# A change to a kernel

A Trainium2 kernel in raw Bass for eight cores. Each change is traced through the code before it is run; then its result is given, and at the end why.

## The reference

~~~python
import math
import jax, jax.numpy as jnp
from jax import lax
import numpy as np
D_MODEL = 1024
BATCH = 4
SEQ = 4096
DEPTH = 1
D_MIX = D_MODEL
W_A = D_MIX // 2
W_B = D_MIX - W_A
CHUNK = 128
HEADS_A = 8
DH_A = W_A // HEADS_A
SPATIAL_INIT_STD = 0.02
S5_GROUP = 16
S5_GROUPS = W_B // S5_GROUP
S5_STATE = 64
DT_MIN = 1e-3
DT_MAX = 1e-1
N_EXPERT_GROUPS = 4
EXPERTS_PER_GROUP = 8
TOP_K = 2
D_EXPERT = 256
PLE_DIM = 256
EPS = 1e-6
kernel_name = "hymba_gmlp_s5_hmoe_block"
def rmsnorm(x, g):
    xf = x.astype(jnp.float32)
    y = xf * lax.rsqrt(jnp.mean(xf * xf, axis=-1, keepdims=True) + EPS)
    return (y * g.astype(jnp.float32)).astype(x.dtype)
def gmlp_mixer(u, v, sgu_gain, w_s, b_s):
    bsz, seq, _ = u.shape
    u = jax.nn.gelu(u)
    v = rmsnorm(jax.nn.gelu(v), sgu_gain)
    v = v.reshape(bsz, seq // CHUNK, CHUNK, HEADS_A, DH_A)
    mask = jnp.tril(jnp.ones((CHUNK, CHUNK), dtype=v.dtype))
    z = jnp.einsum('hts,bcshd->bcthd', w_s * mask, v) + b_s.T[None, None, :, :, None]
    return u * z.reshape(bsz, seq, W_A)
def s5_mixer(s, a_re, a_im, log_dt, b_re, b_im, c_re, c_im, d_skip, w_glu, b_glu):
    dtype = s.dtype
    f32 = jnp.float32
    bsz, seq, _ = s.shape
    sf = s.astype(f32)
    lam = lax.complex(a_re.astype(f32), a_im.astype(f32))
    dt = jnp.exp(log_dt.astype(f32))[:, None]
    a_bar = jnp.exp(lam * dt)
    b_mat = lax.complex(b_re.astype(f32), b_im.astype(f32))
    b_bar = ((a_bar - 1.0) / lam)[..., None] * b_mat
    ug = sf.reshape(bsz, seq, S5_GROUPS, S5_GROUP).astype(jnp.complex64)
    bu = jnp.einsum('gpc,bsgc->bsgp', b_bar, ug)
    a_seq = jnp.broadcast_to(a_bar, bu.shape)
    def combine(left, right):
        a_l, b_l = left
        a_r, b_r = right
        return a_r * a_l, a_r * b_l + b_r
    _, states = lax.associative_scan(combine, (a_seq, bu), axis=1)
    c_mat = lax.complex(c_re.astype(f32), c_im.astype(f32))
    y = jnp.einsum('gcp,bsgp->bsgc', c_mat, states).real.reshape(bsz, seq, W_B)
    y = jax.nn.gelu(y + d_skip.astype(f32) * sf)
    gl = y @ w_glu.astype(f32) + b_glu.astype(f32)
    out = gl[..., :W_B] * jax.nn.sigmoid(gl[..., W_B:])
    return out.astype(dtype)
def hier_moe(xn, w_coarse, b_coarse, w_fine, b_fine, w_gate_e, w_up_e, w_down_e):
    bsz, seq, d = xn.shape
    n = bsz * seq
    xt = xn.reshape(n, d)
    xf = xt.astype(jnp.float32)
    pc = jax.nn.softmax(xf @ w_coarse.astype(jnp.float32) + b_coarse.astype(jnp.float32), axis=-1)
    g_sel = jnp.argmax(pc, axis=-1)
    p_g = jnp.max(pc, axis=-1)
    lf_all = jnp.einsum('nd,gde->nge', xf, w_fine.astype(jnp.float32)) + b_fine.astype(jnp.float32)
    lf = jnp.take_along_axis(lf_all, g_sel[:, None, None], axis=1)[:, 0]
    pf = jax.nn.softmax(lf, axis=-1)
    top_v, top_i = lax.top_k(pf, TOP_K)
    top_w = top_v / jnp.sum(top_v, axis=-1, keepdims=True) * p_g[:, None]
    comb_e = jnp.sum(jax.nn.one_hot(top_i, EXPERTS_PER_GROUP, dtype=jnp.float32) * top_w[..., None], axis=1)
    comb = (jax.nn.one_hot(g_sel, N_EXPERT_GROUPS, dtype=jnp.float32)[:, :, None] * comb_e[:, None, :]).astype(xt.dtype)
    y = jnp.zeros((n, d), dtype=xt.dtype)
    for g in range(N_EXPERT_GROUPS):
        h = jax.nn.silu(jnp.einsum('nd,edf->nef', xt, w_gate_e[g])) * jnp.einsum('nd,edf->nef', xt, w_up_e[g])
        y = y + jnp.einsum('nef,efd->nd', h * comb[:, g, :, None], w_down_e[g])
    return y.reshape(bsz, seq, d)
def setup_inputs(seed: int = 0) -> dict:
    key = jax.random.key(seed)
    ks = iter(jax.random.split(key, 40))
    L, D = DEPTH, D_MODEL
    G, P, C = S5_GROUPS, S5_STATE, S5_GROUP
    NG, EPG, F = N_EXPERT_GROUPS, EXPERTS_PER_GROUP, D_EXPERT
    nrm = lambda shape, std: jax.random.normal(next(ks), shape, jnp.float32) * std
    gain = lambda shape: 1.0 + nrm(shape, 0.02)
    n_idx = jnp.arange(P, dtype=jnp.float32)
    return {
        "x": nrm((BATCH, SEQ, D), 1.0),
        "p": nrm((L, BATCH, SEQ, PLE_DIM), 1.0),
        "norm1": gain((L, D)),
        "w_in": nrm((L, D, 2 * W_A + W_B), D ** -0.5),
        "sgu_norm": gain((L, W_A)),
        "w_spatial": nrm((L, HEADS_A, CHUNK, CHUNK), SPATIAL_INIT_STD),
        "b_spatial": gain((L, HEADS_A, CHUNK)),
        "a_re": -0.5 + nrm((L, G, P), 0.01),
        "a_im": math.pi * n_idx[None, None, :] + nrm((L, G, P), 0.01),
        "log_dt": jax.random.uniform(next(ks), (L, G), jnp.float32, math.log(DT_MIN), math.log(DT_MAX)),
        "b_re": nrm((L, G, P, C), (2 * C) ** -0.5),
        "b_im": nrm((L, G, P, C), (2 * C) ** -0.5),
        "c_re": nrm((L, G, C, P), (2 * P) ** -0.5),
        "c_im": nrm((L, G, C, P), (2 * P) ** -0.5),
        "d_skip": nrm((L, W_B), 1.0),
        "w_glu": nrm((L, W_B, 2 * W_B), W_B ** -0.5),
        "b_glu": nrm((L, 2 * W_B), 0.02),
        "out_norm_a": gain((L, W_A)),
        "out_norm_b": gain((L, W_B)),
        "w_out": nrm((L, D_MIX, D), D_MIX ** -0.5),
        "norm2": gain((L, D)),
        "w_coarse": nrm((L, D, NG), D ** -0.5),
        "b_coarse": nrm((L, NG), 0.01),
        "w_fine": nrm((L, NG, D, EPG), D ** -0.5),
        "b_fine": nrm((L, NG, EPG), 0.01),
        "w_gate_e": nrm((L, NG, EPG, D, F), D ** -0.5),
        "w_up_e": nrm((L, NG, EPG, D, F), D ** -0.5),
        "w_down_e": nrm((L, NG, EPG, F, D), F ** -0.5),
        "norm3": gain((L, D)),
        "w_ple_gate": nrm((L, D, D), D ** -0.5),
        "w_ple_proj": nrm((L, PLE_DIM, D), PLE_DIM ** -0.5),
        "final_norm": gain((D,)),
    }
def reference(x, p, norm1, w_in, sgu_norm, w_spatial, b_spatial, a_re, a_im, log_dt,
              b_re, b_im, c_re, c_im, d_skip, w_glu, b_glu, out_norm_a, out_norm_b,
              w_out, norm2, w_coarse, b_coarse, w_fine, b_fine, w_gate_e, w_up_e,
              w_down_e, norm3, w_ple_gate, w_ple_proj, final_norm):
    h = x
    for i in range(DEPTH):
        hn = rmsnorm(h, norm1[i])
        proj = hn @ w_in[i]
        u = proj[..., :W_A]
        v = proj[..., W_A:2 * W_A]
        s = proj[..., 2 * W_A:]
        o_a = gmlp_mixer(u, v, sgu_norm[i], w_spatial[i], b_spatial[i])
        o_b = s5_mixer(s, a_re[i], a_im[i], log_dt[i], b_re[i], b_im[i], c_re[i], c_im[i],
                       d_skip[i], w_glu[i], b_glu[i])
        mix = jnp.concatenate([rmsnorm(o_a, out_norm_a[i]), rmsnorm(o_b, out_norm_b[i])], axis=-1)
        h = h + mix @ w_out[i]
        h = h + hier_moe(rmsnorm(h, norm2[i]), w_coarse[i], b_coarse[i], w_fine[i], b_fine[i],
                         w_gate_e[i], w_up_e[i], w_down_e[i])
        gate = jax.nn.sigmoid(rmsnorm(h, norm3[i]) @ w_ple_gate[i])
        h = h + gate * (p[i] @ w_ple_proj[i])
    return rmsnorm(h, final_norm)
~~~

## The kernel

This version passes the check below. Parts that the changes do not touch are left out, as marked.

~~~python
import math
import numpy as np
import ml_dtypes
from contextlib import ExitStack
import concourse.bass as bass
import concourse.mybir as mybir
from concourse.bass_utils import run_bass_kernel_spmd
F32 = mybir.dt.float32
BF16 = mybir.dt.bfloat16
I32 = mybir.dt.int32
AF = mybir.ActivationFunctionType
ALU = mybir.AluOpType
SAME_ENG_WAIT = True
N_DMA_SEMS = 124
DMA_CLS = {"hw": (0, 12), "sw": (12, 8), "w0": (20, 8), "wl": (28, 8), "gat": (36, 4), "sct": (40, 4), "out": (44, 8), "xgat": (52, 2), "xsct": (54, 2), "xwl": (56, 2)}
for _e in range(32):
    DMA_CLS[f"xg{_e}"] = (60 + 2 * _e, 1)
    DMA_CLS[f"xs{_e}"] = (61 + 2 * _e, 1)
NO_HALO = False
NE = 32
NB = 10
NBB = 7
NCOL = 152
NTAIL = 24
BASE = 16512
TOP = 229344
WSZ = 128 * 6144
EPS = 1e-6
NTOK = 2048
GELU = AF.Gelu_apprx_tanh
def _is_psum_key(k):
    if isinstance(k, tuple):
        k = k[0]
    return isinstance(k, str) and k.startswith("ps")
# ... lines 35 to 37 left out
    def __init__(self, ap, keys):
        self.ap = ap
        self.keys = tuple(keys) if isinstance(keys, (list, tuple)) else (keys,)
    def __getitem__(self, idx):
        return V(self.ap[idx], self.keys)
    def rk(self, *keys):
        return V(self.ap, keys)
    def re(self, pattern, **kw):
        return V(self.ap.rearrange(pattern, **kw), self.keys)
    def bc(self, shape):
        return V(self.ap.broadcast_to(list(shape)), self.keys)
    def us(self, d):
        return V(self.ap.unsqueeze(d), self.keys)
class Mem:
    def __init__(self, lo, hi):
        self.cur = lo
        self.hi = hi
    def take(self, shape, dtype):
        n = 4 if dtype in (F32, I32) else 2
        for d in shape[1:]:
            n *= d
        off = self.cur
        self.cur = off + (n + 31) // 32 * 32
        assert self.cur <= self.hi, (shape, self.cur, self.hi)
        return off
class Prog:
# ... lines 64 to 66 left out
        self.es = ExitStack()
# ... lines 68 to 76 left out
        self.last = {}
        self.dmas_since_barrier = []
    def tile(self, shape, dtype, key=None, es=None):
        self.uid += 1
        name = f"t{self.uid}"
        t = self.nc.alloc_sbuf_tensor_at(name, list(shape), dtype, offset=(es or self.mem).take(shape, dtype))
        return V(t[:], key or name)
    def ptile(self, shape, dtype, key=None, es=None):
        self.uid += 1
        name = f"p{self.uid}"
        t = (es or self.es).enter_context(self.nc.psum_tensor(name, list(shape), dtype))
        return V(t[:], key or name)
    def _s(self, k):
        s = self.st.get(k)
        if s is None:
            s = self.st[k] = {"w": [], "r": [], "war": [], "pw": [], "pr": [], "blk": None}
        if self.blk != s["blk"]:
            if self.blk is not None:
                s["pw"] = list(set(s["pw"] + s["w"]))
                s["pr"] = list(set(s["pr"] + s["r"] + s["war"]))
            s["blk"] = self.blk
        return s
    def add(self, eng, fn, reads=(), writes=(), pwrites=(), is_dma=False, extra_deps=(), cls=None):
        op = Op()
        op.eng = eng
        op.fn = fn
        op.signal = False
        op.seq = 0
        op.is_dma = is_dma
        op.idx = len(self.ops)
        op.blk = self.blk
        deps = set(extra_deps)
        for k in reads:
            s = self._s(k)
            deps.update(s["w"])
            deps.update(s["pw"])
            if _is_psum_key(k):
                for r_ in s["r"] + s["pr"]:
                    if self.ops[r_].eng != eng:
                        deps.add(r_)
            s["r"].append(op.idx)
        for k in writes:
            s = self._s(k)
            for part in ("r", "w", "war", "pr", "pw"):
                deps.update(s[part])
            s["w"] = [op.idx]
            s["r"] = []
            s["war"] = []
            if self.blk is None:
                s["pr"] = []
                s["pw"] = []
        for k in pwrites:
            s = self._s(k)
            if s["r"] or (self.blk is None and s["pr"]):
                s["war"] = list(set(s["r"] + s["w"]))
                s["r"] = []
                s["w"] = []
                if self.blk is None:
                    s["war"] = list(set(s["war"] + s["pr"] + s["pw"]))
                    s["pr"] = []
                    s["pw"] = []
            deps.update(s["pr"])
            deps.update(s["pw"])
            deps.update(s["war"])
            s["w"].append(op.idx)
        deps.discard(op.idx)
        if is_dma:
            cls = cls or ("sw" if eng == "pool" else "hw")
            base, cnt = DMA_CLS[cls]
            k = self.cls_n.get(cls, 0)
            self.cls_n[cls] = k + 1
            op.slot = base + k % cnt
            self.dma_uses[op.slot] += 1
            op.target = 16 * self.dma_uses[op.slot]
            if cls != "w0":
                self.dmas_since_barrier.append(op.idx)
        elif fn is not None:
            self.last[eng] = op.idx
        op.deps = deps
        self.ops.append(op)
        return op
    def barrier(self):
        deps = set(self.last.values()) | set(self.dmas_since_barrier)
        self.dmas_since_barrier = []
        for e in ("pe", "act", "dve", "pool", "sp"):
            self.add(e, None, extra_deps=deps)
        self.st = {k: v for k, v in self.st.items() if k in self.keep}
    def emit(self, final_wait_keys=()):
# ... lines 165 to 167 left out
        def skip_same(dop, op):
            return dop.eng == op.eng and (not op.is_dma) and (dop.eng == "pe" or not SAME_ENG_WAIT)
# ... lines 170 to 181 left out
        sems = {e: self.es.enter_context(nc.semaphore(f"sem_{e}")) for e in engs}
        dsem = [self.es.enter_context(nc.semaphore(f"dsem{i}")) for i in range(N_DMA_SEMS)]
        streams = {e: [op for op in ops if op.eng == e] for e in engs}
        def run(eng_name, eng):
            waited = {}
            def one(op):
# ... lines 188 to 205 left out
                for key, val in need.items():
                    if waited.get(key, 0) >= val:
                        continue
                    waited[key] = val
# ... lines 210 to 222 left out
            def note(op):
                nonlocal done_seq
                if op.is_dma:
                    done_dma[op.slot] = op.target
                elif op.signal:
                    done_seq = op.seq
# ... lines 229 to 261 left out
        with nc.Block() as block:
            @block.tensor
            def _(e):
                run("pe", e)
            @block.scalar
            def _(e):
                run("act", e)
            @block.vector
            def _(e):
                run("dve", e)
            @block.gpsimd
            def _(e):
                for most in (NTOK - 1, 2 * NTOK - 1):
                    self.bounds[most] = e.alloc_register(f"bound{most}")
                    e.reg_mov(self.bounds[most], most)
                run("pool", e)
            @block.sync
            def _(e):
                run("sp", e)
        self.es.close()
    def _rw(self, out, ins, pw):
        reads = []
        for x in ins:
            if isinstance(x, V):
                reads.extend(x.keys)
        if pw:
            return dict(reads=reads, pwrites=list(out.keys))
        return dict(reads=reads, writes=list(out.keys))
    @staticmethod
    def _a(x):
        return x.ap if isinstance(x, V) else x
    def tt(self, out, a, b, op, eng="dve", pw=False):
        self.add(eng, lambda e: e.tensor_tensor(out=out.ap, in0=a.ap, in1=b.ap, op=op), **self._rw(out, (a, b), pw))
    def ts(self, out, a, s1, op0, s2=None, op1=None, eng="dve", pw=False):
        kw = {}
        if op1 is not None:
            kw["op1"] = op1
        self.add(eng, lambda e: e.tensor_scalar(out=out.ap, in0=a.ap, scalar1=self._a(s1), scalar2=self._a(s2), op0=op0, **kw),
                 **self._rw(out, (a, s1, s2), pw))
    def stt(self, out, a, s, b, op0, op1, pw=False):
        self.add("dve", lambda e: e.scalar_tensor_tensor(out=out.ap, in0=a.ap, scalar=self._a(s), in1=b.ap, op0=op0, op1=op1),
                 **self._rw(out, (a, s, b), pw))
    def actf(self, out, a, func, scale=None, bias=None, accum=None, pw=False):
        kw = {}
        if scale is not None:
            kw["scale"] = self._a(scale)
        if bias is not None:
            kw["bias"] = self._a(bias)
        rw = self._rw(out, (a, scale, bias), pw)
        if accum is not None:
            kw["accum_out"] = accum.ap
            rw.setdefault("writes", [])
            rw["writes"] = list(rw["writes"]) + list(accum.keys)
        self.add("act", lambda e: e.activation(out=out.ap, in_=a.ap, func=func, **kw), **rw)
    def cp(self, out, a, eng="dve", pw=False):
        if eng == "act":
            self.add("act", lambda e: e.copy(out=out.ap, in_=a.ap), **self._rw(out, (a,), pw))
        else:
            self.add(eng, lambda e: e.tensor_copy(out=out.ap, in_=a.ap), **self._rw(out, (a,), pw))
    def mm(self, out, lhsT, rhs, start, stop):
        self.add("pe", lambda e: e.matmul(out.ap, lhsT=lhsT.ap, rhs=rhs.ap, start=start, stop=stop),
                 reads=list(lhsT.keys) + list(rhs.keys), pwrites=list(out.keys))
    def tr(self, out, a, ident):
        self.add("pe", lambda e: e.transpose(out=out.ap, in_=a.ap, identity=ident.ap),
                 reads=list(a.keys) + list(ident.keys), pwrites=list(out.keys))
    def scan(self, out, d0, d1, init):
        self.add("dve", lambda e: e.tensor_tensor_scan(out=out.ap, data0=d0.ap, data1=d1.ap, initial=self._a(init),
                                                        op0=ALU.mult, op1=ALU.add),
                 **self._rw(out, (d0, d1, init), True))
    def recip(self, out, a):
        self.add("dve", lambda e: e.reciprocal(out=out.ap, in_=a.ap), **self._rw(out, (a,), False))
    def dma(self, out, a, q="sp", pw=False, cls=None, **kw):
        oap = self._a(out)
        iap = self._a(a)
        rd = list(a.keys) if isinstance(a, V) else []
        wk = list(out.keys) if isinstance(out, V) else ["OUT"]
        which = dict(pwrites=wk) if (pw or not isinstance(out, V)) else dict(writes=wk)
        self.add(q, lambda e: e.dma_start(out=oap, in_=iap, **kw), reads=rd, is_dma=True, cls=cls, **which)
    def gather(self, out, table, idx, most, cls="gat"):
        self.add("pool", lambda e: e.indirect_dma_start(out=out.ap, out_offset=None, in_=table.ap,
                                                        in_offset=bass.IndirectOffsetOnAxis(ap=idx.ap, axis=0),
                                                        bounds_check=self.bounds[most], oob_is_err=False),
                 reads=list(table.keys) + list(idx.keys), writes=list(out.keys), is_dma=True, cls=cls)
    def scatter(self, table, idx, a, most, cls="sct"):
        self.add("pool", lambda e: e.indirect_dma_start(out=table.ap, out_offset=bass.IndirectOffsetOnAxis(ap=idx.ap, axis=0),
                                                        in_=a.ap, in_offset=None, bounds_check=self.bounds[most], oob_is_err=False),
                 reads=list(a.keys) + list(idx.keys), pwrites=list(table.keys), is_dma=True, cls=cls)
def pipeline(nt, stages, t0=0):
    ns = len(stages)
    for step in range(nt - t0 + ns - 1):
        for s_ in reversed(range(ns)):
            t = t0 + step - s_
            if t0 <= t < nt:
                stages[s_](t)
def build_program(nc):
    P = Prog(nc)
    I = {}
    def din(name, shape, dt=F32):
        I[name] = nc.dram_tensor(name, list(shape), dt, kind="ExternalInput").ap()
    din("x", [NTOK, 1024]); din("xprev", [NTOK, 1024]); din("p", [NTOK, 256])
    din("w_in", [1024, 1536]); din("w_glu", [512, 1024]); din("w_out", [1024, 1024])
    din("w_pg", [1024, 1024]); din("w_pp", [256, 1024])
    din("wall", [NE * WSZ])
    din("wr", [1024, 36]); din("br", [1, 36])
    din("gvec", [6, 1024])
    din("bsp", [128, 512]); din("wsT", [8, 128, 128]); din("maskS", [128, 128]); din("gT", [128, 8])
# ... lines 368 to 371 left out
    out_d = nc.dram_tensor("out", [NTOK, 1024], F32, kind="ExternalOutput").ap()
    xnd = V(nc.dram_tensor("xnd", [NTOK, 1024], BF16, kind="Internal").ap(), "xnd")
    hd = nc.dram_tensor("hd", [NTOK, 1024], F32, kind="Internal").ap()
    yd = V(nc.dram_tensor("yd", [2 * NTOK, 1024], F32, kind="Internal").ap(), "yd")
    P.mem = Mem(BASE, TOP)
    ident = P.tile([128, 128], F32, "ident")
    identb = P.tile([128, 128], BF16, "identb")
    P.dma(ident, I["ident"])
    P.cp(identb, ident)
    gbc = P.tile([128, 1024], F32, "gbc")
    mixTb = P.tile([128, 4, NTOK], BF16, "mixTb", es=Mem(TOP - 16384, TOP))
    HLO = P.mem.cur + 32
    es_t = Mem(HLO, TOP)
    wts = P.tile([128, 2, 16], F32, "wts", es=es_t)
    gidx = P.tile([128, NCOL], I32, "gidx", es=es_t)
    sidx = P.tile([128, NCOL], I32, "sidx", es=es_t)
    fl = P.tile([1, 32], I32, "fl", es=es_t)
    tfl = P.tile([1, 1], I32, "tfl", es=es_t)
    tend = P.tile([128, 32], F32, "tend", es=es_t)
    pcol = P.tile([128, 1], F32, "pcol", es=es_t)
    tsrc = P.tile([1, 32], I32, "tsrc", es=es_t)
    for e_ in range(NE):
        P.flags[("x", e_)] = fl[:, e_:e_ + 1]
    P.flags["tail"] = tfl
    HEND = es_t.cur
    def load_gain(row, n=1024, col0=0):
        P.dma(gbc[:, 0:n], I["gvec"][row:row + 1, col0:col0 + n].partition_broadcast(128).rearrange("p a n -> p (a n)"))
    nhalf = P.tile([128, 1], F32, "nhalf")
    P.add("dve", lambda e: e.memset(nhalf.ap, -0.5), writes=["nhalf"])
    def rstd_from_ss(ss, n, tmp, out):
        P.ts(tmp, ss, 1.0 / n, ALU.mult, s2=EPS, op1=ALU.add, eng="pool")
        P.tt(out, tmp, nhalf, ALU.pow, eng="pool")
    def norm_tm(src, dst_bf, scratch, ss, tmp, rstd, lo_bf=None, xf=None):
        P.actf(scratch, src, AF.Square, accum=ss)
        rstd_from_ss(ss, 1024, tmp, rstd)
        if lo_bf is None:
            P.stt(dst_bf, src, rstd, gbc, ALU.mult, ALU.mult)
        else:
            P.stt(xf, src, rstd, gbc, ALU.mult, ALU.mult)
            P.cp(dst_bf, xf, eng="act")
            P.tt(lo_bf, xf, dst_bf, ALU.subtract)
    es_a = Mem(HLO, TOP - 16384)
    sm = lambda shape, key=None, dt=F32: P.tile(shape, dt, key, es=es_a)
    NSEG = 64
    NCH = 128
    rho = P.tile([128, 16], F32, "rho", es=es_a)
    Rr = P.tile([128, 16, NSEG], F32, "Rr", es=es_a); Ri = P.tile([128, 16, NSEG], F32, "Ri", es=es_a)
    QTp = P.tile([128, 32, 2, 128], BF16, "QTp", es=es_a)
    MT = P.tile([128, 32, 128], BF16, "MT", es=es_a)
    PT = P.tile([128, 16, 2, 128], BF16, "PT", es=es_a)
    Wins = P.tile([128, 8, 512], BF16, "Wins", es=es_a)
    P.dma(Wins, I["w_in"][:, 1024:1536].rearrange("(c p) f -> p c f", p=128), q="pool")
    gT1 = P.tile([128, 8], F32, "gT1", es=es_a); P.dma(gT1, I["gT"])
    es_s = Mem(es_a.cur, es_a.hi)
    sm = lambda shape, key=None, dt=F32: P.tile(shape, dt, key, es=es_s)
# ... lines 427 to 434 left out
    def view(t, shape):
        n = 1
        for d in shape[1:]:
            n *= d
        v = t[:, 0:n]
        if len(shape) == 3:
            return v.re("p (a b) -> p a b", a=shape[1])
        if len(shape) == 4:
            return v.re("p (a b c) -> p a b c", a=shape[1], b=shape[2])
        return v
    def newt(shape=(128, 16)):
        return sm(list(shape))
    def cmul(orr, oi, ar, ai, br_, bi_, shape):
        t1, t2, t3, t4 = [view(t, shape) for t in ctmp]
        P.tt(t1, ar, br_, ALU.mult); P.tt(t2, ai, bi_, ALU.mult)
        P.tt(t3, ar, bi_, ALU.mult); P.tt(t4, ai, br_, ALU.mult)
        P.tt(orr, t1, t2, ALU.subtract, pw=True); P.tt(oi, t3, t4, ALU.add, pw=True)
    MAGIC = 12582912.0
# ... lines 453 to 464 left out
    for bit in (16, 8, 4, 2, 1):
        bsel = newt(); P.ts(bsel, mneg, float(1 - bit), ALU.add, s2=0.0, op1=ALU.max)
        bb = newt(); P.ts(bb, bsel, 1.0, ALU.min)
        m2_ = newt(); P.stt(m2_, bb, -float(bit), mneg, ALU.mult, ALU.add); mneg = m2_
# ... lines 469 to 475 left out
    def horner(coefs, u):
        acc = newt(); P.ts(acc, u, coefs[-1], ALU.mult)
        for c in reversed(coefs[1:-1]):
            nxt = newt(); P.stt(nxt, acc, c, u, ALU.add, ALU.mult); acc = nxt
        return acc
# ... lines 481 to 570 left out
    Wglu = P.tile([128, 4, 1024], BF16, "Wglu", es=es_a)
    P.dma(Wglu, I["w_glu"].rearrange("(c p) f -> p c f", p=128), q="pool")
    bglu_bc = P.tile([128, 1024], F32, "bglu_bc", es=es_a)
# ... lines 574 to 578 left out
    xT_blk = P.tile([128, 8, 1024], BF16, "xTblk", es=es_a)
    Zb2 = [P.tile([128, 32, 8, 16], BF16, f"Zb{i}", es=es_a) for i in range(2)]
    Ub2 = [P.tile([128, 32, 128], BF16, f"Ub{i}", es=es_a) for i in range(2)]
    T1 = P.tile([128, 8, NSEG], F32, "T1", es=es_a); T2 = P.tile([128, 8, NSEG], F32, "T2", es=es_a)
    TA = P.tile([128, 8, NSEG], F32, "TA", es=es_a); TB = P.tile([128, 8, NSEG], F32, "TB", es=es_a)
    Xr2 = [P.tile([128, 16, NCH + 1], BF16, f"Xr{i}", es=es_a) for i in range(2)]
    Xi2 = [P.tile([128, 16, NCH + 1], BF16, f"Xi{i}", es=es_a) for i in range(2)]
    xin_r = P.tile([128, 16], F32, "xin_r", es=es_a); xin_i = P.tile([128, 16], F32, "xin_i", es=es_a)
    P.add("dve", lambda e: e.memset(xin_r.ap, 0.0), writes=["xin_r"])
    P.add("dve", lambda e: e.memset(xin_i.ap, 0.0), writes=["xin_i"])
    ds2 = [P.tile([128, 8, 8, 16], BF16, f"ds_bf{i}", es=es_a) for i in range(2)]
    ypre2 = [P.tile([128, 8, 128], F32, f"ypre{i}", es=es_a) for i in range(2)]
    y_bf = P.tile([128, 8, 512], BF16, "y_bf", es=es_a)
    obn = y_bf
    xst = [P.tile([128, 1024], F32, f"xst{i}", es=es_a) for i in range(2)]
    xnb = [P.tile([128, 1024], BF16, f"xnb{i}", es=es_a) for i in range(4)]
    sq_scr = P.tile([128, 1024], BF16, "sq_scr", es=es_a)
    gas = [P.tile([128, 512], F32, f"ga{i}", es=es_a) for i in range(3)]
    gss = [P.tile([128, 512], F32, f"gs{i}", es=es_a) for i in range(3)]
    sst3 = [P.tile([128, 1], F32, f"ssg{i}", es=es_a) for i in range(3)]
    stmp3 = [P.tile([128, 1], F32, f"stg{i}", es=es_a) for i in range(3)]
    srs3 = [P.tile([128, 1], F32, f"srg{i}", es=es_a) for i in range(3)]
    sst = [P.tile([128, 1], F32, f"ss{i}", es=es_a) for i in range(2)]
    stmp = [P.tile([128, 1], F32, f"stmp{i}", es=es_a) for i in range(2)]
    srs = [P.tile([128, 1], F32, f"srs{i}", es=es_a) for i in range(2)]
    cr1 = P.tile([128, 8], F32, "cr1", es=es_a); cr2 = P.tile([128, 8], F32, "cr2", es=es_a)
# ... lines 605 to 610 left out
    def psN_q(q):
        return psN[:, q, :].rk(("psN", q // 2))
    def psN_bank(b_):
        return psN[:, 2 * b_:2 * b_ + 2, :].re("p a b -> p (a b)").rk(("psN", b_))
# ... lines 615 to 617 left out
        t0 = (blk % 2) * 1024
# ... lines 619 to 651 left out
    def A_level1(blk, halves=(0, 1)):
# ... lines 653 to 655 left out
        for hf in halves:
# ... lines 657 to 665 left out
            for seg in range(NCH // NSEG):
# ... lines 667 to 679 left out
                L = NSEG - 1
# ... lines 681 to 690 left out
    def A_out(blk, part):
        t0 = (blk % 2) * 1024
        zb = Zb2[blk % 2]; ub = Ub2[blk % 2]
        Xr = Xr2[blk % 2]; Xi = Xi2[blk % 2]
        yT = ub.re("p (ct j) c -> p ct j c", ct=4)
        if part == 0:
            for ct in range(4):
                def pY(hh, ct=ct):
                    return psZ[hh] if ct % 2 == 0 else (psAf if hh == 0 else psBf)[:, 0:512]
                ds_ = ds2[ct % 2]; yp_ = ypre2[ct % 2]
                for gl in range(8):
# ... lines 702 to 706 left out
                    P.mm(o, ub[:, g, :], MT[:, g, :], False, True)
                P.tt(ds_, zb[:, ct * 8:(ct + 1) * 8], dsk_bc[:, ct * 128:(ct + 1) * 128].re("p (g c) -> p g c", g=8).us(2).bc((128, 8, 8, 16)), ALU.mult, eng="pool")
                ypv = yp_.re("p j (g c) -> p g j c", g=8)
                for hh in range(2):
# ... lines 711 to 719 left out
        def pglu(j, hh):
            return (psZ[hh] if j % 2 == 0 else (psA if hh == 0 else psB)[:, 0, :])
        def g_s0(j):
            for hh in range(2):
                for ct in range(4):
                    P.mm(pglu(j, hh), yT[:, ct, j, :], Wglu[:, ct, hh * 512:(hh + 1) * 512], ct == 0, ct == 3)
        def g_s1(j):
            P.tt(gas[j % 3], pglu(j, 0), bglu_bc[:, 0:512], ALU.add)
            P.tt(gss[j % 3], pglu(j, 1), bglu_bc[:, 512:1024], ALU.add)
            P.actf(gss[j % 3], gss[j % 3], AF.Sigmoid)
        def g_s2(j):
            P.tt(gas[j % 3], gas[j % 3], gss[j % 3], ALU.mult)
            P.actf(sq_scr[:, 0:512], gas[j % 3], AF.Square, accum=sst3[j % 3])
            rstd_from_ss(sst3[j % 3], 512, stmp3[j % 3], srs3[j % 3])
        def g_s3(j):
            P.stt(obn[:, j, :], gas[j % 3], srs3[j % 3], gob_bc, ALU.mult, ALU.mult, pw=True)
        pipeline(8, [g_s0, g_s1, g_s2, g_s3])
        for ct in range(4):
            pq = psN_bank(ct % 2)
            for j in range(8):
                P.tr(pq[:, j * 128:(j + 1) * 128], obn[:, j, ct * 128:(ct + 1) * 128], identb)
            dst = mixTb[:, ct, t0:t0 + 1024].re("p (c j) -> p j c", j=8)
            P.cp(dst, pq.re("p (j c) -> p j c", j=8), eng="act", pw=True)
    if not NO_HALO:
        A_front(0)
        A_front(1)
        A_level1(0)
    A_front(2)
    if not NO_HALO:
        A_level1(1)
    A_front(3)
# ... lines 751 to 754 left out
    A_out(2, 1)
    A_out(3, 0)
    A_out(3, 1)
    P.barrier()
    es_ps.close()
    load_gain(0)
    es_b = Mem(HEND + NBB * 12288, TOP - 16384)
    Winuv = P.tile([128, 8, 1024], BF16, "Winuv", es=es_b)
    Winu = Winuv[:, :, 0:512].rk("Winu"); Winv = Winuv[:, :, 512:1024].rk("Winv")
    P.dma(Winu, I["w_in"][:, 0:512].rearrange("(c p) f -> p c f", p=128), q="pool")
    P.dma(Winv, I["w_in"][:, 512:1024].rearrange("(c p) f -> p c f", p=128), q="pool")
    Wout = P.tile([128, 8, 1024], BF16, "Wout", es=es_b)
    P.dma(Wout, I["w_out"].rearrange("(c p) f -> p c f", p=128), q="pool")
    wring = P.tile([128, NB * 6144], BF16, "wring", es=Mem(HEND, TOP))
    P.keep = {("W", k) for k in range(NB)}
    def wload(e_):
        k = e_ % NB
        P.dma(wring[:, k * 6144:(k + 1) * 6144].rk(("W", k)), I["wall"][e_ * WSZ:(e_ + 1) * WSZ].rearrange("(p n) -> p n", p=128),
              q="pool", cls="w0", max_dma_last_dim=8192)
    bsp = P.tile([128, 512], F32, "bsp", es=es_b); P.dma(bsp, I["bsp"])
    sgu_bc = P.tile([128, 512], F32, "sgu_bc", es=es_b)
    P.dma(sgu_bc, I["gvec"][5:6, 0:512].partition_broadcast(128).rearrange("p a n -> p (a n)"))
    goa_bc = P.tile([128, 512], F32, "goa_bc", es=es_b)
    P.dma(goa_bc, I["gvec"][4:5, 0:512].partition_broadcast(128).rearrange("p a n -> p (a n)"))
    wsTf = P.tile([128, 8, 128], F32, "wsTf", es=es_b)
    P.dma(wsTf, I["wsT"].rearrange("h s t -> s h t"))
    maskS = P.tile([128, 128], F32, "maskS", es=es_b); P.dma(maskS, I["maskS"])
    wsTb = P.tile([128, 8, 128], BF16, "wsTb", es=es_b)
    P.tt(wsTb, wsTf, maskS.us(1).bc((128, 8, 128)), ALU.mult)
    def ring(n, shape, dt, name):
        return [P.tile(shape, dt, f"{name}{i}", es=es_b) for i in range(n)]
# ... lines 786 to 791 left out
    sqb = P.tile([128, 1024], BF16, "sqb", es=es_b)
    NS = 3
# ... lines 794 to 803 left out
    def rstd3(j, t, n):
        rstd_from_ss(ssb[j][t % NS], n, stb[j][t % NS], srb[j][t % NS])
    def hdr(t):
        return V(hd[t * 128:(t + 1) * 128, :], ("hd", t))
    def b_s0(t):
        P.dma(xsb[t % 2], I["x"][t * 128:(t + 1) * 128, :])
        P.actf(sqb, xsb[t % 2], AF.Square, accum=ssb[0][t % NS])
        rstd3(0, t, 1024)
    def b_s1(t):
        P.stt(xnbt[t % 2], xsb[t % 2], srb[0][t % NS], gbc, ALU.mult, ALU.mult)
        for dc in range(8):
            P.tr(psTt[:, dc, :], xnbt[t % 2][:, dc * 128:(dc + 1) * 128], identb)
    def b_s1b(t):
        P.cp(xnTt[t % 2], psTt, eng="dve")
    def b_s2(t):
        for dc in range(8):
            P.mm(psU[t % 2], xnTt[t % 2][:, dc, :], Winu[:, dc, :], dc == 0, dc == 7)
        for dc in range(8):
            P.mm(psV, xnTt[t % 2][:, dc, :], Winv[:, dc, :], dc == 0, dc == 7)
    def b_s3(t):
        P.actf(vg[t % 2], psV, GELU)
        P.actf(ug[t % 3], psU[t % 2], GELU)
        P.actf(sqb[:, 0:512], vg[t % 2], AF.Square, accum=ssb[1][t % NS])
        rstd3(1, t, 512)
    def b_s4(t):
        P.stt(vbf[t % 2], vg[t % 2], srb[1][t % NS], sgu_bc, ALU.mult, ALU.mult)
        for hh in range(8):
            P.mm(psZ[:, hh * 64:(hh + 1) * 64], wsTb[:, hh, :], vbf[t % 2][:, hh * 64:(hh + 1) * 64], True, True)
    def b_s5(t):
        P.tt(oa[t % 2], psZ, bsp, ALU.add)
        P.tt(oa[t % 2], oa[t % 2], ug[t % 3], ALU.mult)
        P.actf(sqb[:, 0:512], oa[t % 2], AF.Square, accum=ssb[2][t % NS])
        rstd3(2, t, 512)
    def b_s6(t):
        P.stt(oan[t % 2], oa[t % 2], srb[2][t % NS], goa_bc, ALU.mult, ALU.mult)
        for ct in range(4):
            P.tr(psX[:, ct, :], oan[t % 2][:, ct * 128:(ct + 1) * 128], identb)
    def b_s6b(t):
        P.cp(mTa[t % 2], psX[:, 0:4, :], eng="act")
        P.dma(xsb2[t % 2], I["x"][t * 128:(t + 1) * 128, :])
    def b_s7(t):
        cols = slice(t * 128, (t + 1) * 128)
        for hh in range(2):
            o = psD[:, hh * 512:(hh + 1) * 512]
            for kk in range(8):
                lhs = mTa[t % 2][:, kk, :] if kk < 4 else mixTb[:, kk - 4, cols]
                P.mm(o, lhs, Wout[:, kk, hh * 512:(hh + 1) * 512], kk == 0, kk == 7)
        P.tt(hst[t % 2], xsb2[t % 2], psD, ALU.add)
        P.dma(hdr(t), hst[t % 2])
        if t % 2 == 0 and t // 2 < NBB:
            wload(t // 2)
    pipeline(16, [b_s0, b_s1, b_s1b, b_s2, b_s3, b_s4, b_s5, b_s6, b_s6b, b_s7])
    P.barrier()
    es_ps.close()
    RLO = HEND + NB * 12288
    es_m = Mem(RLO, TOP)
    ring = wring
    for e_ in range(NBB, NB):
        wload(e_)
    load_gain(1)
    es_n = Mem(RLO, TOP)
    br_bc = P.tile([128, 36], F32, "br_bc", es=es_n)
    P.dma(br_bc, I["br"].partition_broadcast(128).rearrange("p a n -> p (a n)"))
    cst = P.tile([128, 384], F32, "cst", es=es_n)
    P.dma(cst, I["cst"])
    logit = P.tile([128, 16, 36], F32, "logit", es=es_n)
    es_r = Mem(es_n.cur, TOP)
    wrf = P.tile([128, 8, 36], F32, "wrf", es=es_n)
    P.dma(wrf, I["wr"].rearrange("(c p) f -> p c f", p=128))
    wrh = P.tile([128, 8, 36], BF16, "wrh", es=es_n); wrl = P.tile([128, 8, 36], BF16, "wrl", es=es_n)
    P.cp(wrh, wrf); P.tt(wrl, wrf, wrh, ALU.subtract)
    def ringn(n, shape, dt, name):
        return [P.tile(shape, dt, f"{name}{i}", es=es_n) for i in range(n)]
    xfs = ringn(3, [128, 1024], F32, "xf")
    sq2 = P.tile([128, 1024], BF16, "sq2", es=es_n)
# ... lines 879 to 885 left out
    psLG = [P.ptile([128, 512], F32, f"psLG{i}", es=es_ps) for i in range(2)]
    hin = ringn(4, [128, 1024], F32, "hin")
    def hk2(t):
        return hin[t % 4]
    def n_sg(t):
        P.dma(hin[t % 4], hdr(t))
    def n_s0(t):
        P.actf(sq2, hk2(t), AF.Square, accum=ss2[t % 3])
        rstd_from_ss(ss2[t % 3], 1024, st2[t % 3], sr2[t % 3])
    def n_s1(t):
        P.stt(xfs[t % 3], hk2(t), sr2[t % 3], gbc, ALU.mult, ALU.mult)
        P.cp(xhi[t % 3], xfs[t % 3], eng="act")
        P.dma(V(xnd.ap[t * 128:(t + 1) * 128, :], "xnd"), xhi[t % 3], pw=True)
        P.tt(xlo[t % 2], xfs[t % 3], xhi[t % 3], ALU.subtract)
    def n_s2(t):
        for dc in range(8):
            P.tr(psH[t % 2][:, dc, :], xhi[t % 3][:, dc * 128:(dc + 1) * 128], identb)
        for dc in range(8):
            P.tr(psLo[t % 2][:, dc, :], xlo[t % 2][:, dc * 128:(dc + 1) * 128], identb)
    def n_s2b(t):
        P.cp(hiTt[t % 2], psH[t % 2], eng="act")
        P.cp(loTt[t % 2], psLo[t % 2], eng="dve")
    def n_s3(t):
        terms = []
        for dc in range(8):
            terms += [(hiTt[t % 2][:, dc, :], wrh[:, dc, :]), (hiTt[t % 2][:, dc, :], wrl[:, dc, :]), (loTt[t % 2][:, dc, :], wrh[:, dc, :])]
        for n_, (l_, r_) in enumerate(terms):
            P.mm(psLG[t % 2][:, 0:36], l_, r_, n_ == 0, n_ == len(terms) - 1)
        P.tt(logit[:, t, :], psLG[t % 2][:, 0:36], br_bc, ALU.add, pw=True)
    pipeline(16, [n_sg, lambda t: None, n_s0, n_s1, n_s2, n_s2b, n_s3])
    P.barrier()
    es_ps.close()
    rt = lambda shape, dt=F32: P.tile(shape, dt, None, es=es_r)
    AXX = mybir.AxisListType.X
    def reduce_x(out, in_, op):
        P.add("dve", lambda e: e.tensor_reduce(out=out.ap, in_=in_.ap, axis=AXX, op=op),
              reads=list(in_.keys), writes=list(out.keys))
# ... lines 923 to 926 left out
    onesb = rt([128, 128], BF16)
    P.add("pool", lambda e: e.memset(onesb.ap, 1.0), writes=list(onesb.keys))
    ones32 = rt([128, 32])
    P.add("pool", lambda e: e.memset(ones32.ap, 1.0), writes=list(ones32.keys))
    S4 = (128, 16, 4); S8 = (128, 16, 8)
    def onehot_max(src, desc, shape, mx):
        reduce_x(mx, src, ALU.max)
        ge = rt(list(shape)); P.tt(ge, src, mx.us(2).bc(shape), ALU.is_ge)
        P.tt(ge, ge, desc.us(1).bc(shape), ALU.mult)
        mk = rt([128, 16]); reduce_x(mk, ge, ALU.max)
        oh = rt(list(shape)); P.tt(oh, desc.us(1).bc(shape), mk.us(2).bc(shape), ALU.is_equal)
        return oh
# ... lines 939 to 945 left out
    SGE = (128, 16, 4, 8)
# ... lines 947 to 973 left out
    HB = 63.5 / 128
    na = rt([128, 32]); P.ts(na, psNe[:, 0:32], 1.0 / 128, ALU.mult, s2=HB, op1=ALU.add)
    nb = rt([128, 32]); P.ts(nb, na, MAGIC2, ALU.add)
    tnum = rt([128, 32]); P.ts(tnum, nb, -MAGIC2 - 4.0, ALU.add, s2=0.0, op1=ALU.max)
    P.scan(tend, ones32, tnum, 0.0)
    tb = rt([128, 32]); P.tt(tb, tend, tnum, ALU.subtract)
    P.stt(tb, tb, 128.0, e256, ALU.mult, ALU.subtract)
    adj = rt([128, 32]); P.ts(adj, tb, 7680.0, ALU.add)
    P.ts(fl, psNe[0:1, 0:32], -256.0, ALU.add, s2=0.0, op1=ALU.max)
    P.cp(tfl, tend[0:1, 31:32])
    S32 = (128, 16, 32)
# ... lines 985 to 999 left out
    RH = [rt([128, 8, NCOL]) for _ in range(2)]
# ... lines 1001 to 1012 left out
    P.cp(sidx, row, eng="act")
# ... lines 1014 to 1017 left out
    def ringm(n, shape, dt, name):
        return [P.tile(shape, dt, f"{name}{i}", es=es_m) for i in range(n)]
    NXG = 3
    stg = ringm(3, [128, 2048], F32, "stg")
    xg = ringm(NXG, [128, 2, 1024], BF16, "xg")
    xgT = ringm(2, [128, 8, 256], BF16, "xgT")
    gsb = ringm(2, [128, 512], BF16, "gsb")
    heT = ringm(2, [128, 2, 256], BF16, "heT")
    ysb = ringm(4, [128, 1024], F32, "ysb")
    xgX = ringm(1, [128, 2, 1024], BF16, "xgX")[0]
    xgTX = ringm(1, [128, 8, 256], BF16, "xgTX")[0]
    heTX = ringm(1, [128, 2, 256], BF16, "heTX")[0]
    es_ps = ExitStack()
    psXg = [P.ptile([128, 8, 128], BF16, f"psXg{i}", es=es_ps) for i in range(2)]
# ... lines 1032 to 1034 left out
    for t_ in xg + [xgX]:
        P.add("pool", lambda e, t_=t_: e.memset(t_.ap, 0.0), writes=[(t_.keys[0], 0), (t_.keys[0], 1)])
    yn = [0]
    def half(t_, c):
        return t_[:, c, :].rk((t_.keys[0], c))
    def c_t(src, dst, nc_):
        for c in range(nc_):
            for dc in range(8):
                P.tr(psXg[c][:, dc, :], half(src, c)[:, dc * 128:(dc + 1) * 128], identb)
            P.cp(dst[:, :, c * 128:(c + 1) * 128], psXg[c], pw=True)
    def c_u(k, xT_, dst, b, n=256):
        for a, ps in ((0, psG[b]), (1, psU[b])):
            for ft in range(2):
                for dc in range(8):
                    c0 = k * 6144 + a * 2048 + dc * 256 + ft * 128
                    P.mm(ps[:, ft, 0:n], ring[:, c0:c0 + 128].rk(("W", k)), xT_[:, dc, 0:n], dc == 0, dc == 7)
        g_ = gsb[b].re("p (a n) -> p a n", a=2)[:, :, 0:n]
        P.actf(g_, psG[b][:, :, 0:n], AF.Silu)
        P.tt(dst[:, :, 0:n], g_, psU[b][:, :, 0:n], ALU.mult)
    def c_d(k, hT_, c, col, scls):
        w = ring[:, k * 6144 + 4096:(k + 1) * 6144].rk(("W", k))
        y_ = ysb[yn[0] % 4]
        yn[0] += 1
        for hh in range(2):
            for ft in range(2):
                c0 = ft * 1024 + hh * 512
                P.mm(psY[hh], hT_[:, ft, c * 128:(c + 1) * 128], w[:, c0:c0 + 512], ft == 0, ft == 1)
            P.cp(y_[:, hh * 512:(hh + 1) * 512], psY[hh], eng=("dve" if hh == 0 else "act"), pw=True)
        P.scatter(yd, sidx[:, col:col + 1], y_, 2 * NTOK - 1, cls=scls)
    def extra(cols, blk, k, gcls, scls):
        P.blk = blk
        n_ = len(cols)
        for c in range(n_):
            P.gather(half(xgX, c), xnd, gidx[:, cols[c]:cols[c] + 1], NTOK - 1, cls=gcls)
        c_t(xgX, xgTX, n_)
        c_u(k, xgTX, heTX, 0, 128 * n_)
        for c in range(n_):
            c_d(k, heTX, c, cols[c], scls)
        P.blk = None
    Wpg = ring[:, 12288:20480].re("p (c f) -> p c f", c=8).rk("Wpg")
    Wpp = ring[:, 20480:22528].re("p (c f) -> p c f", c=2).rk("Wpp")
    pieces = [(e_, j) for e_ in range(NB, NE) for j in range(3)]
    when = {}
    for e_ in range(NB, NE):
        when.setdefault(max(e_ - NB, (e_ - NB + 1) * (NE - 3) // (NE - NB)), []).append(e_)
    nst = [0]
    def stage_piece():
        n = nst[0]
        if n >= len(pieces):
            return
        nst[0] += 1
        e_, j = pieces[n]
        src = I["wall"][e_ * WSZ:(e_ + 1) * WSZ].rearrange("(p n) -> p n", p=128)[:, j * 2048:(j + 1) * 2048]
        P.dma(stg[n % 3], src, cls="wl")
    def cast_expert(e_):
        k = e_ % NB
        for j in range(3):
            n = (e_ - NB) * 3 + j
            st = stg[n % 3]
            c0 = k * 6144 + j * 2048
            for q in range(2):
                on_dve = (j == 0) or (j == 2 and q == 0)
                P.cp(ring[:, c0 + q * 1024:c0 + (q + 1) * 1024].rk(("W", k)), st[:, q * 1024:(q + 1) * 1024], eng=("dve" if on_dve else "act"), pw=True)
            stage_piece()
    for _ in range(3):
        stage_piece()
    def m_w(e_):
        for c in range(2):
            P.gather(half(xg[e_ % NXG], c), xnd, gidx[:, 2 * e_ + c:2 * e_ + c + 1], NTOK - 1)
    def m_t(e_):
        c_t(xg[e_ % NXG], xgT[e_ % 2], 2)
    def m_u(e_):
        c_u(e_ % NB, xgT[e_ % 2], heT[e_ % 2], e_ % 2)
    def m_d(e_):
        for c in range(2):
            c_d(e_ % NB, heT[e_ % 2], c, 2 * e_ + c, "sct")
        extra([64 + 2 * e_, 65 + 2 * e_], ("x", e_), e_ % NB, f"xg{e_}", f"xs{e_}")
        for f_ in when.get(e_, []):
            cast_expert(f_)
        if e_ == 24:
            P.dma(Wpg.rk("Wpg", ("W", 2), ("W", 3)), I["w_pg"].rearrange("(c p) f -> p c f", p=128), q="pool")
            P.dma(Wpp.rk("Wpp", ("W", 3)), I["w_pp"].rearrange("(c p) f -> p c f", p=128), q="pool")
    nop = lambda i: None
    assert NE % NB == 2
    pipeline(NE, [m_w, nop, m_t, m_u, m_d])
    P.blk = "tail"
    tcol = P.tile([128, 1], F32, "tcol", es=es_m)
    tcolb = P.tile([128, 1], BF16, "tcolb", es=es_m)
    tcm = P.tile([128, 32], F32, "tcm", es=es_m)
    P.ts(tcm, tend, pcol, ALU.is_le)
    P.add("dve", lambda e: e.tensor_reduce(out=tcol.ap, in_=tcm.ap, axis=mybir.AxisListType.X, op=ALU.add),
          reads=list(tcm.keys), writes=list(tcol.keys))
    P.ts(tcolb, tcol, float(NE - 1), ALU.min)
    P.mm(psY[0][0:1, 0:32], tcolb, identb[:, 0:32], True, True)
    P.ts(tsrc, psY[0][0:1, 0:32], float(WSZ), ALU.mult)
    def tload(i):
        k = i % 2
        def fn(e):
            with e.register(f"tl{i}") as r:
                e.reg_load(r, tsrc.ap[0:1, i:i + 1])
                v = bass.RuntimeValue.of_register_unchecked(r, min_val=0, max_val=(NE - 1) * WSZ)
                ins = e.dma_start(out=ring.ap[:, k * 6144:(k + 1) * 6144], in_=I["wall"][bass.ds(v, WSZ)].rearrange("(p n) -> p n", p=128),
                                  max_dma_last_dim=8192)
                got = e.get_value_cache().lookup(v * 4)
                if got is not None:
                    e.free_register(got.val)
            return ins
        P.add("pool", fn, reads=list(tsrc.keys), writes=[("W", k)], is_dma=True, cls="xwl")
    for i in range(NTAIL):
        tload(i)
        extra([128 + i], "tail", i % 2, "xgat", "xsct")
        P.blk = "tail"
    P.blk = None
    P.keep = set()
# ... lines 1149 to 1151 left out
    NH = 9
    load_gain(2)
    gbc2 = P.tile([128, 1024], F32, "gbc2", es=es_3)
    P.dma(gbc2, I["gvec"][3:4, :].partition_broadcast(128).rearrange("p a n -> p (a n)"))
    def ring3(n, shape, dt, name):
        return [P.tile(shape, dt, f"{name}{i}", es=es_3) for i in range(n)]
# ... lines 1158 to 1161 left out
    sq3 = P.tile([128, 1024], BF16, "sq3", es=es_3)
# ... lines 1163 to 1171 left out
    def hk_(t):
        return hrow[t % NH]
    ygs = [ring3(2, [128, 1024], F32, f"yg{k}_") for k in range(2)]
    def c_sg(t):
        P.dma(pst[t % 3], I["p"][t * 128:(t + 1) * 128, :])
        P.dma(hk_(t), hdr(t))
        for k in range(2):
            P.dma(ygs[k][t % 2], V(yd.ap[k * NTOK + t * 128:k * NTOK + (t + 1) * 128, :], "yd"))
    def c_s0(t):
        for k in range(2):
            P.stt(hk_(t), ygs[k][t % 2], wts[:, k, t:t + 1], hk_(t), ALU.mult, ALU.add)
        P.actf(sq3, hk_(t), AF.Square, accum=ss3[0][t % NS3])
        rstd_from_ss(ss3[0][t % NS3], 1024, st3[0][t % NS3], sr3[0][t % NS3])
    def c_s1(t):
        P.stt(xh3[t % 2], hk_(t), sr3[0][t % NS3], gbc, ALU.mult, ALU.mult)
        P.cp(pbf[t % 2], pst[t % 3], eng="act")
        for dc in range(8):
            P.tr(psT3[t % 2][:, dc, :], xh3[t % 2][:, dc * 128:(dc + 1) * 128], identb)
        for kk in range(2):
            P.tr(pslot(t)[:, kk, :], pbf[t % 2][:, kk * 128:(kk + 1) * 128], identb)
    def pslot(t):
        b = 2 * (t % 2)
        return psP3[:, b:b + 2, :]
    def c_s1b(t):
        P.cp(x3T[t % 2], psT3[t % 2], eng="act")
        P.cp(pTt[t % 2], pslot(t), eng="act")
    def c_s2(t):
        for hh in range(2):
            hs = slice(hh * 512, (hh + 1) * 512)
            g_ = psGt[(2 * t + hh) % 3]
            for dc in range(8):
                P.mm(g_, x3T[t % 2][:, dc, :], Wpg[:, dc, hs], dc == 0, dc == 7)
            for kk in range(2):
                P.mm(psPp[hh], pTt[t % 2][:, kk, :], Wpp[:, kk, hs], kk == 0, kk == 1)
            P.actf(gts[t % 2][:, hs].rk(("gts", t % 2, hh)), g_, AF.Sigmoid)
            P.tt(gts[t % 2][:, hs].rk(("gts", t % 2, hh)), gts[t % 2][:, hs].rk(("gts", t % 2, hh)), psPp[hh], ALU.mult)
    def c_s3(t):
        P.tt(hk_(t), hk_(t), gts[t % 2].rk(("gts", t % 2, 0), ("gts", t % 2, 1)), ALU.add, eng="pool")
    def c_s4(t):
        P.actf(sq3, hk_(t), AF.Square, accum=ss3[1][t % NS3])
        rstd_from_ss(ss3[1][t % NS3], 1024, st3[1][t % NS3], sr3[1][t % NS3])
    def c_s5(t):
        P.stt(ost[t % 2], hk_(t), sr3[1][t % NS3], gbc2, ALU.mult, ALU.mult)
        P.dma(out_d[t * 128:(t + 1) * 128, :], ost[t % 2])
# ... lines 1216 to 1218 left out
    P.emit(final_wait_keys=["OUT"])
# ... lines 1220 to 1237 left out
def _pg(a):
    return np.ascontiguousarray(a.reshape(16, 2, 64).transpose(1, 2, 0).reshape(128, 16))
def _pgc(a):
    return np.ascontiguousarray(a.reshape(16, 2, 64, 16).transpose(1, 2, 0, 3).reshape(128, 256))
# ... lines 1242 to 1276 left out
def run(inputs, cores=8):
    nc = bass.Bass("TRN2", target_bir_lowering=False)
    build_program(nc)
    in_maps = make_in_maps(inputs)[:cores]
    res = run_bass_kernel_spmd(nc, in_maps, core_ids=list(range(cores)))
    return res.results
def kernel(**inputs):
    results = run(inputs)
    out = np.zeros((4, 4096, 1024), np.float32)
    for c in range(8):
        b, half = c // 2, c % 2
        out[b, half * NTOK:(half + 1) * NTOK] = results[c]["out"]
    return out
~~~

## The check

Each version is built for the chip and then run in the instruction-level simulator with its race detector on. The run must end, and the outputs must be finite and agree with the reference within bounds. A version can fail by a data race, a semaphore race, a deadlock, NaN or inf, wrong values, a read of memory that it has not written, or a refusal by the build. The simulator fills memory that was never written with NaN and refuses most reads of bytes that still belong to an earlier tile.

## Change 1, to the kernel above

~~~diff
--- before.py
+++ after.py
@@ -346,13 +346,15 @@
         self.add("pool", lambda e: e.indirect_dma_start(out=table.ap, out_offset=bass.IndirectOffsetOnAxis(ap=idx.ap, axis=0),
                                                         in_=a.ap, in_offset=None, bounds_check=self.bounds[most], oob_is_err=False),
                  reads=list(a.keys) + list(idx.keys), pwrites=list(table.keys), is_dma=True, cls=cls)
-def pipeline(nt, stages, t0=0):
+def pipeline(nt, stages, t0=0, last=None):
     ns = len(stages)
     for step in range(nt - t0 + ns - 1):
         for s_ in reversed(range(ns)):
             t = t0 + step - s_
             if t0 <= t < nt:
                 stages[s_](t)
+        if last is not None and step >= t0 + ns - 1:
+            last(step - ns + 1)
 def build_program(nc):
     P = Prog(nc)
     I = {}
@@ -393,6 +395,7 @@
     for e_ in range(NE):
         P.flags[("x", e_)] = fl[:, e_:e_ + 1]
     P.flags["tail"] = tfl
+    wrf = P.tile([128, 8, 36], F32, "wrf", es=es_t)
     HEND = es_t.cur
     def load_gain(row, n=1024, col0=0):
         P.dma(gbc[:, 0:n], I["gvec"][row:row + 1, col0:col0 + n].partition_broadcast(128).rearrange("p a n -> p (a n)"))
@@ -758,6 +761,7 @@
     P.barrier()
     es_ps.close()
     load_gain(0)
+    P.dma(wrf, I["wr"].rearrange("(c p) f -> p c f", p=128))
     es_b = Mem(HEND + NBB * 12288, TOP - 16384)
     Winuv = P.tile([128, 8, 1024], BF16, "Winuv", es=es_b)
     Winu = Winuv[:, :, 0:512].rk("Winu"); Winv = Winuv[:, :, 512:1024].rk("Winv")
@@ -770,7 +774,7 @@
     def wload(e_):
         k = e_ % NB
         P.dma(wring[:, k * 6144:(k + 1) * 6144].rk(("W", k)), I["wall"][e_ * WSZ:(e_ + 1) * WSZ].rearrange("(p n) -> p n", p=128),
-              q="pool", cls="w0", max_dma_last_dim=8192)
+              q="pool", cls="w0", max_dma_last_dim=1024)
     bsp = P.tile([128, 512], F32, "bsp", es=es_b); P.dma(bsp, I["bsp"])
     sgu_bc = P.tile([128, 512], F32, "sgu_bc", es=es_b)
     P.dma(sgu_bc, I["gvec"][5:6, 0:512].partition_broadcast(128).rearrange("p a n -> p (a n)"))
@@ -858,8 +862,6 @@
     RLO = HEND + NB * 12288
     es_m = Mem(RLO, TOP)
     ring = wring
-    for e_ in range(NBB, NB):
-        wload(e_)
     load_gain(1)
     es_n = Mem(RLO, TOP)
     br_bc = P.tile([128, 36], F32, "br_bc", es=es_n)
@@ -868,8 +870,6 @@
     P.dma(cst, I["cst"])
     logit = P.tile([128, 16, 36], F32, "logit", es=es_n)
     es_r = Mem(es_n.cur, TOP)
-    wrf = P.tile([128, 8, 36], F32, "wrf", es=es_n)
-    P.dma(wrf, I["wr"].rearrange("(c p) f -> p c f", p=128))
     wrh = P.tile([128, 8, 36], BF16, "wrh", es=es_n); wrl = P.tile([128, 8, 36], BF16, "wrl", es=es_n)
     P.cp(wrh, wrf); P.tt(wrl, wrf, wrh, ALU.subtract)
     def ringn(n, shape, dt, name):
@@ -889,6 +889,8 @@
         return hin[t % 4]
     def n_sg(t):
         P.dma(hin[t % 4], hdr(t))
+        if t % 4 == 2 and NBB + t // 4 < NB:
+            wload(NBB + t // 4)
     def n_s0(t):
         P.actf(sq2, hk2(t), AF.Square, accum=ss2[t % 3])
         rstd_from_ss(ss2[t % 3], 1024, st2[t % 3], sr2[t % 3])
@@ -1042,12 +1044,13 @@
             for dc in range(8):
                 P.tr(psXg[c][:, dc, :], half(src, c)[:, dc * 128:(dc + 1) * 128], identb)
             P.cp(dst[:, :, c * 128:(c + 1) * 128], psXg[c], pw=True)
-    def c_u(k, xT_, dst, b, n=256):
+    def c_u(k, xT_, b, n=256):
         for a, ps in ((0, psG[b]), (1, psU[b])):
             for ft in range(2):
                 for dc in range(8):
                     c0 = k * 6144 + a * 2048 + dc * 256 + ft * 128
                     P.mm(ps[:, ft, 0:n], ring[:, c0:c0 + 128].rk(("W", k)), xT_[:, dc, 0:n], dc == 0, dc == 7)
+    def c_g(dst, b, n=256):
         g_ = gsb[b].re("p (a n) -> p a n", a=2)[:, :, 0:n]
         P.actf(g_, psG[b][:, :, 0:n], AF.Silu)
         P.tt(dst[:, :, 0:n], g_, psU[b][:, :, 0:n], ALU.mult)
@@ -1067,7 +1070,8 @@
         for c in range(n_):
             P.gather(half(xgX, c), xnd, gidx[:, cols[c]:cols[c] + 1], NTOK - 1, cls=gcls)
         c_t(xgX, xgTX, n_)
-        c_u(k, xgTX, heTX, 0, 128 * n_)
+        c_u(k, xgTX, 0, 128 * n_)
+        c_g(heTX, 0, 128 * n_)
         for c in range(n_):
             c_d(k, heTX, c, cols[c], scls)
         P.blk = None
@@ -1104,19 +1108,22 @@
     def m_t(e_):
         c_t(xg[e_ % NXG], xgT[e_ % 2], 2)
     def m_u(e_):
-        c_u(e_ % NB, xgT[e_ % 2], heT[e_ % 2], e_ % 2)
+        c_u(e_ % NB, xgT[e_ % 2], e_ % 2)
+    def m_g(e_):
+        c_g(heT[e_ % 2], e_ % 2)
     def m_d(e_):
         for c in range(2):
             c_d(e_ % NB, heT[e_ % 2], c, 2 * e_ + c, "sct")
         extra([64 + 2 * e_, 65 + 2 * e_], ("x", e_), e_ % NB, f"xg{e_}", f"xs{e_}")
-        for f_ in when.get(e_, []):
-            cast_expert(f_)
         if e_ == 24:
             P.dma(Wpg.rk("Wpg", ("W", 2), ("W", 3)), I["w_pg"].rearrange("(c p) f -> p c f", p=128), q="pool")
             P.dma(Wpp.rk("Wpp", ("W", 3)), I["w_pp"].rearrange("(c p) f -> p c f", p=128), q="pool")
+    def m_c(e_):
+        for f_ in when.get(e_, []):
+            cast_expert(f_)
     nop = lambda i: None
     assert NE % NB == 2
-    pipeline(NE, [m_w, nop, m_t, m_u, m_d])
+    pipeline(NE, [m_w, nop, m_t, m_u, m_g, m_d], last=m_c)
     P.blk = "tail"
     tcol = P.tile([128, 1], F32, "tcol", es=es_m)
     tcolb = P.tile([128, 1], BF16, "tcolb", es=es_m)
~~~

### Trace

**Step 1. The diff, hunk by hunk.**
- `pipeline` gains `last`, called after all stages of a step, with argument `step - ns + 1`.
- `wrf` moves from `es_n` to `es_t`, so `HEND` rises by 8·36·4 = 1152 bytes. Its DMA moves to the start of phase B.
- `wload` uses `max_dma_last_dim=1024` instead of 8192.
- `wload(7..9)` move from the start of the router phase into `n_sg`.
- `c_u` is split into `c_u` (matmuls into `psG[b]`, `psU[b]`) and `c_g` (`gsb[b]`, `heT` or `heTX`). `extra` calls both.
- A stage `m_g` is added. `cast_expert` leaves `m_d` for `m_c`, which is passed as `last`.

**Step 2. `wrf` bytes and order.** Can phase A overwrite `wrf`? `es_a = Mem(HLO, TOP - 16384)` does overlay it. The new `P.dma(wrf, ...)` follows the `P.barrier()` that ends phase A, so phase A is finished by then. The first readers are `P.cp(wrh, wrf)` and `P.tt(wrl, wrf, ...)`, after the barrier that ends phase B. The DMA is of class "hw", so `self.dmas_since_barrier.append(op.idx)` makes that barrier wait for it. The name and bytes match.

**Step 3. Space.** `HLO` is 16512+512+256+4096+32 = 21408. The older `es_t` tiles take 1792, so `HEND` goes from 23200 to 24352.
- `RLO` = 24352 + 122880 = 147232. The printed `es_m` tiles take 74752, plus 192 for the tail tiles, ending at 222176 against 229344.
- `es_b` runs from 110368 to 212960, which is 102592 bytes. Its ring declarations are left out. Sizes inferred from their uses come to about 101.7 KB, which fits narrowly, but the total cannot be formed exactly.

No overflow is shown.

**Step 4. `wload` pieces.** A row of 6144 elements splits into 6 pieces of 1024, or 768 runs over 128 partitions. That is far below the descriptor limits. It is still a cast issued from Pool, which the Trainium skill's DMA page requires for casting. The bytes moved are unchanged.

**Step 5. `wload` in `n_sg`.** The condition `t % 4 == 2 and NBB + t // 4 < NB` gives 7 at t=2, 8 at t=6 and 9 at t=10; t=14 gives 10 and is refused. All three slots are loaded once. They end at `RLO`, where `es_n` begins, and phase B's tiles there are behind the barrier. `P.keep` holds `("W", k)` across the next barrier, so `c_u` still depends on them. Reuse of a "w0" semaphore slot is handled in `emit`, which is partly left out. These loads close.

**Step 6. The new pipeline order.** With ns = 6, step s runs `m_d(s-5)`, `m_g(s-4)`, `m_u(s-3)`, `m_t(s-2)`, the no-op, `m_w(s)`, then `m_c(s-5)`.
- Step 5: `m_d(0)`, `m_g(1)`, `m_u(2)`, `m_t(3)`, `m_w(5)`, `m_c(0)`.
- Step 20: `m_d(15)`, `m_g(16)`, `m_u(17)`, `m_t(18)`, `m_w(20)`, `m_c(15)`.
- Step 36: `m_d(31)`, `m_c(31)`.

`xg` has 3 buffers. `m_t(s-2)` is emitted before `m_w(s)`, and the distance between gather and transpose remains 2. `xgT` is written by `m_t(s-2)` after `m_u(s-3)`, one buffer apart. `heT[e%2]` is written by `m_g(e)` after `m_d(e-1)`, and `m_d(e)` reads it before `m_g(e+2)`. Those rotate correctly.

**Step 7. Do `psG` and `psU` survive from `m_u` to `m_g`?** `m_u(e+1)` fills `psG[(e+1)%2]` in one step. In the next step `m_d(e)` comes before `m_g(e+1)`, and it contains `extra`, whose call `c_u(k, xgTX, 0, 128 * n_)` writes bank pair 0. For odd e, e+1 is even, so pair 0 still holds unread results. For example, in step 6 `m_d(1)` runs `extra` over `psG[0]`, which `m_u(2)` filled in step 5, before `m_g(2)` reads it. The tracker orders these accesses, so no race arises; the values are replaced. The block is conditional on `fl`, set from the count minus 256, so this bites only where an odd expert holds more than 256 tokens. The average is 2·2048/32 = 128, so it is possible but depends on data.

**Step 8. Do casts precede their readers?** `cast_expert(f)` is keyed at `max(e_ - NB, (e_ - NB + 1) * (NE - 3) // (NE - NB))`, with NE=32 and NB=10.
- f=10: max(0, 29//22 = 1) = 1. `m_c(1)` is at the end of step 6; `m_u(10)` is in step 13. Fine.
- f=21: max(11, 348//22 = 15) = 15, end of step 20; `m_u(21)` is in step 24. Fine.
- f=30: max(20, 609//22 = 27) = 27, end of step 32; `m_u(30)` is in step 33. Fine, by one step.
- f=31: max(21, 638//22 = 29) = 29. `m_c(29)` comes at the end of step 34, and `m_u(31)` is in step 31+3 = 34.

Within step 34 the stage loop runs first and `last(step - ns + 1)` follows it. So the matmuls of `m_u(31)` are recorded before the casts for expert 31.

**Step 9. What `m_u(31)` reads.** Its slot is 31 % 10 = 1. The last write there is `cast_expert(21)`, since 21 % 10 = 1 and no expert between lands on 1. The reads of `("W", 1)` depend on those casts. The later casts of 31 use `pw=True`, and `s["r"]` makes them wait for the reads. The program is therefore ordered and race-free, with initialised data, but expert 31's tokens pass through expert 21's gate and up weights.

In the old order the cast sat in `m_d(29)` at step 33, before `m_u(31)` at step 34. In the new order `m_d(31)`, in step 36, uses expert 31's down weights, so its result mixes two experts. `c_d` scatters this to `yd`, and `c_s0` adds it with weight `wts`. The values are finite.

**Step 10. Remaining places.** Can the staging ring stall? Each `cast_expert` reads `stg[n % 3]` and then calls `stage_piece()`, so the order is kept. `Wpg` goes to slots 2 and 3 in `m_d(24)` at step 29. Their last experts, 22 and 23, had `m_d` in steps 27 and 28, so those bytes are free. The tail reloads slots 0 and 1 after the pipeline. No cycle appears, because dependencies point only to earlier ops.

**Step 11. Weighing.** The late cast of expert 31 is met on every schedule and every core where that expert has tokens, about 128 on average. The `psG[0]` overwrite adds to it only when an odd expert overflows. Both give finite, ordered, wrong numbers. The forecast is a failed comparison with the reference, with a small remainder for a loose bound on the few affected rows.

Verdict before the run: it gives wrong values (chance of passing: 4 in 100).

### Result

The version gave wrong values.

~~~text
output 0 (4, 4096, 1024): relative error 5.232e-02 (under 2e-2 is asked for); farthest at (2, 1951, 616): 0.27655476331710815 for -1.3181354999542236
~~~

## Trying a fix

Steps 8 and 9 give the finite error 5.232e-02: `m_u(31)` precedes `m_c(29)` in step 34. Step 7's `psG[0]` overwrite may contribute. The schedule must move casts earlier, and `extra` needs the free pair; slot parity supplies it, since `NB` is even. Row 1951 identifies neither.

~~~diff
--- before.py
+++ after.py
@@ -1071,6 +1071,6 @@
             P.gather(half(xgX, c), xnd, gidx[:, cols[c]:cols[c] + 1], NTOK - 1, cls=gcls)
         c_t(xgX, xgTX, n_)
-        c_u(k, xgTX, 0, 128 * n_)
-        c_g(heTX, 0, 128 * n_)
+        c_u(k, xgTX, k % 2, 128 * n_)
+        c_g(heTX, k % 2, 128 * n_)
         for c in range(n_):
             c_d(k, heTX, c, cols[c], scls)
@@ -1081,5 +1081,5 @@
     when = {}
     for e_ in range(NB, NE):
-        when.setdefault(max(e_ - NB, (e_ - NB + 1) * (NE - 3) // (NE - NB)), []).append(e_)
+        when.setdefault(max(e_ - NB, (e_ - NB + 1) * (NE - 4) // (NE - NB)), []).append(e_)
     nst = [0]
     def stage_piece():
~~~

Expert 31 is now cast by `m_c(28)`, at the end of step 33, before `m_u(31)`. Every key is at most f-3 and at least f-10, so no cast is late or overwrites a live slot. `extra` in `m_d(e)` uses pair e % 2, already drained by `m_g(e)` and refilled only by `m_u(e+2)`. No space is added. Conditional use of the second pair and the left-out `emit` lines carry the remaining risk. Chance of passing: 92 in 100.

The patched version passed the check.

The run confirms that both edits together bring the values within bounds; the patched version was not run on a chip. The patch cures the late cast and keeps `m_g` and `last=m_c`. Its price is that some casts are recorded one step earlier than under the failing version's keys. The `k % 2` edit was not tested alone, so whether the pair overwrite fired stays unproven. The printed code shows no further place to mend.

## Why change 1 failed

The deciding rule comes from the code: dependencies follow the order in which ops are recorded, so a read takes whatever was recorded before it. Before the change, `cast_expert` sat in `m_d`, a step ahead of the reader, and `c_u` also consumed its own PSUM pair, so no result stayed live across `extra`. A chip would be harmed too, since the recorded order itself feeds the wrong weights.

The trace in hindsight. The forecast of wrong values was right, and steps 8 and 9 decided it; both recount correctly. With the failing version's keys, 31 is the only expert whose key exceeds its number minus 3. Step 9 says too much in one respect: only the first 256 tokens of expert 31 meet the old weights, since any further ones go through `extra` in step 36, or through the tail, after the right weights are loaded. Step 7's overwrite is a real second fault by the code, and the patched version removes it too; whether it fired in the failing run is not shown. Step 3's 101.7 KB rested on left-out ring declarations, and step 5's semaphore reuse on the partly left-out `emit`. The results show that the build accepted the space and that the patched version's run ended with correct values.

To carry over. When a software pipeline gains a stage or a refill moves within or between steps, recompute for every index, the last included, whether the refill is still recorded before its first reader and after the last reader of the old contents, and check whether a conditional helper reuses a PSUM pair that now stays live between steps.
